# A change to a kernel

A Trainium2 kernel in Tile. Each change is traced through the code before it is run; then its result is given, and at the end why.

## The inputs

From the reference program:

~~~python
D_MODEL = 1024
BATCH = 1
SEQ = 256
DEPTH = 2
MIX_WIDTH = D_MODEL
N_DA_HEADS = 4
DA_HEAD_DIM = 64
DA_V_DIM = 2 * DA_HEAD_DIM
DA_WIDTH = N_DA_HEADS * DA_V_DIM
N_GDN_HEADS = 4
GDN_HEAD_DIM = 128
GDN_WIDTH = N_GDN_HEADS * GDN_HEAD_DIM
CONV_WIDTH = 4
GDN_CHUNK = 64
Q_BLOCK = 128
ROPE_THETA = 10000.0
DA_Q_COLS = N_DA_HEADS * 2 * DA_HEAD_DIM
DA_K_COLS = N_DA_HEADS * 2 * DA_HEAD_DIM
DA_V_COLS = DA_WIDTH
GDN_QKV_COLS = 3 * GDN_WIDTH
GDN_Z_COLS = GDN_WIDTH
GDN_A_COLS = N_GDN_HEADS
GDN_B_COLS = N_GDN_HEADS
D_IN_PROJ = DA_Q_COLS + DA_K_COLS + DA_V_COLS + GDN_QKV_COLS + GDN_Z_COLS + GDN_A_COLS + GDN_B_COLS
D_FF_DENSE = 2816
N_EXPERTS = 8
TOP_K = 2
D_FF_EXPERT = 3584
EXPERT_BLOCK = 256
N_DENSE = (DEPTH + 1) // 2
N_MOE = DEPTH // 2
DEEPNORM_ALPHA = (2.0 * DEPTH) ** 0.25
DEEPNORM_BETA = (8.0 * DEPTH) ** -0.25
LN_EPS = 1e-5
RMS_EPS = 1e-6
kernel_name = "hybrid_diffattn_gdn_deepnorm_moe"
~~~

The reference program's inputs, by name, type and shape:

~~~text
x: float32 [1, 256, 1024]
positions: int32 [1, 256]
w_in: float32 [2, 1024, 3592]
conv_w: float32 [2, 4, 1536]
a_log: float32 [2, 4]
dt_bias: float32 [2, 4]
gdn_norm_w: float32 [2, 128]
lam_q1: float32 [2, 64]
lam_k1: float32 [2, 64]
lam_q2: float32 [2, 64]
lam_k2: float32 [2, 64]
subln_w: float32 [2, 128]
w_out: float32 [2, 1024, 1024]
ln1_g: float32 [2, 1024]
ln1_b: float32 [2, 1024]
ln2_g: float32 [2, 1024]
ln2_b: float32 [2, 1024]
ffn_w_gate: float32 [1, 1024, 2816]
ffn_w_up: float32 [1, 1024, 2816]
ffn_w_down: float32 [1, 2816, 1024]
router_w: float32 [1, 1024, 8]
moe_w_gate: float32 [1, 8, 1024, 3584]
moe_w_up: float32 [1, 8, 1024, 3584]
moe_w_down: float32 [1, 8, 3584, 1024]
~~~

## The kernel

This version passes the check below. Parts that the changes do not touch are left out, as marked.

~~~python
# ... lines 1 to 3 stand in the diff
import concourse.bass as bass
import concourse.tile as tile
from concourse import mybir
from concourse._compat import with_exitstack
F32 = mybir.dt.float32
F32R = mybir.dt.float32r
I32 = mybir.dt.int32
AF = mybir.ActivationFunctionType
ALU = mybir.AluOpType
AX = mybir.AxisListType
PSUM = bass.MemoryType.PSUM
P = 128
T = 256
NB = 2
D = 1024
KD = 8
H = 4
HD = 128
FF = 2816
NE = 8
FE = 3584
ALPHA = 4.0 ** 0.25
LN_EPS = 1e-5
RMS_EPS = 1e-6
BIG = 1e30
C_ID, C_CUM, C_RANK, C_ONE, C_CAUSAL, C_DEC, C_IOTA, C_SMALL = range(8)
S_ID, S_LEV = 0, 1
C_COLS = C_SMALL * P + 32 + 6 * 32
# ... lines 32 to 37 stand in the diff
TURN = (1, 4, 2, 5, 3, 6, 7)
WB = 4
ORDER = "kkkkqvqqvvqQnmvIILbIIIIIQKKIQKQVKISVISIISVICVPPCCwCwOOOxOx"
LNEXP = "natural_log_exp_and_others"
def constants():
    import numpy as np
    i = np.arange(P)
    r, c = i[:, None], i[None, :]
    freq = np.power(np.float32(10000.0), -np.arange(0, 64, 2, dtype=np.float32) / np.float32(64.0))
    parts = [r == c, np.broadcast_to(freq[None, :], (P, 32)), r <= c, r < c, np.ones((P, P)),
             np.where(c <= r, 0.0, -BIG), np.where(r <= c, 0.0, -BIG), np.broadcast_to(c, (P, P))]
    r, c = r % 32, c[:, :32]
    parts.append(r == c)
    for lev in range(5):
        s = 1 << lev
        parts.append((r // s % 2 == 1) & (c // s == r // s - 1))
    return np.concatenate([np.asarray(p, dtype=np.float32) for p in parts], axis=1)
@with_exitstack
def trunk(ctx, tc, x, positions, w_in, conv_w, a_log, dt_bias, gdn_norm_w, lam_q1, lam_k1, lam_q2, lam_k2,
# ... lines 57 to 59 left out
    V, S, G, PE = nc.vector, nc.scalar, nc.gpsimd, nc.tensor
    cpool = ctx.enter_context(tc.tile_pool(name="cpool", bufs=1))
    ring = ctx.enter_context(tc.tile_pool(name="ring", bufs=RING))
    wpool = ctx.enter_context(tc.tile_pool(name="wpool", bufs=WB))
    xpool = ctx.enter_context(tc.tile_pool(name="xpool", bufs=1))
    ps = ctx.enter_context(tc.tile_pool(name="ps", bufs=2, space=PSUM))
    cnt = [0]
    def nm(s):
        cnt[0] += 1
        return f"{s}_{cnt[0]}"
    def bank(tag):
        return ps.tile([P, 512], F32, tag=tag, name=nm("ps_" + tag))
# ... lines 72 to 76 left out
    def pin(ins):
        return tc.keep_in_program_order(ins)
    def mm(o, lhsT, rhs, start, stop):
        return PE.matmul(o, lhsT, rhs, start=start, stop=stop, skip_group_check=True)
    def wstat(banks, wh, wl, xT, k0, nk, cols, outs):
        for f, (i, off, opens) in enumerate(outs):
            for w in (wh, wl):
                for j in range(nk):
                    k = k0 + j
                    a = w[:, j * cols + f * P:j * cols + (f + 1) * P]
                    o = banks[i][:, off:off + T]
                    x_ = xT[k // 4][:, k % 4]
                    mm(o, a, x_[:, 0], k == 0 and opens and w is wh, k == KD - 1 and w is wl)
                    if w is wh:
                        mm(o, a, x_[:, 1], False, False)
    def xt_tiles(what):
        return [xpool.tile([P, KD // 2, 2, T], F32R, tag=f"xT{i}", name=nm(what), bufs=1) for i in range(2)]
    def xstat(outs, xT, k0, nk, b, wh, wl, cols, K, kbase=0):
        n = cols // len(outs)
        for w in (wh, wl):
            for j in range(nk):
                k = k0 + j
                for c in range(2 if w is wh else 1):
                    x_ = xT[k // 4][:, k % 4, c, b * P:(b + 1) * P]
                    for i, o in enumerate(outs):
                        mm(o, x_, w[:, j * cols + i * n:j * cols + (i + 1) * n],
                           kbase + k == 0 and w is wh and c == 0, kbase + k == K - 1 and w is wl)
    def xlast(outs, xT, subs, b, K, k0=0, n0=0):
        for i, o in enumerate(outs, n0):
            for k, wh, wl in subs:
                for w in (wh, wl):
                    for c in range(2 if w is wh else 1):
                        mm(o, xT[(k - k0) // 4][:, (k - k0) % 4, c, b * P:(b + 1) * P], w[:, i * 512:(i + 1) * 512], False,
                           k == K - 1 and w is wl)
    WC, WH = 2048, 1040
    extra = []
# ... lines 113 to 115 left out
    def load(src, nk, cols, parts=1, cut=1):
        pool = extra[0] if extra and SLOTS[turn[0] % len(SLOTS)] == "x" else ring
        turn[0] += 1
        raw = pool.tile([P, WC], F32, tag="raw", name=nm("raw"))
        rv = raw[:, :nk * cols].rearrange("p (k c) -> p k c", c=cols)
        n = nk // parts
        for i in range(parts):
            m = cols // (cut if i == parts - 1 else 1)
            for c in range(0, cols, m):
                ins = nc.sync.dma_start(rv[:, i * n:(i + 1) * n, c:c + m], src[:, i * n:(i + 1) * n, c:c + m])
                if extra:
                    pin(ins)
        return raw, nk, cols
    def halves(ld, cut=1, count=2):
        raw, nk, cols = ld
        m = nk * cols // count
        for i in range(count):
            pool, size = wpool, WH
            if extra:
                turn[1] += 1
                if turn[1] % 2 == 0:
                    pool, size = extra[1], 1024
            wh = pool.tile([P, size], F32R, tag="wh", name=nm("wh"))
            wl = pool.tile([P, size], F32R, tag="wl", name=nm("wl"))
            n = m // (cut if i else 1)
# ... lines 141 to 149 stand in the diff
    def piece(src, nk, cols, parts=1, cut=1):
        return halves(load(src, nk, cols, parts, cut), cut)
    pre_ctx = ExitStack()
    pre = pre_ctx.enter_context(tc.tile_pool(name="pre", bufs=1))
    cst0 = cpool.tile([P, P + 32], F32, name="cst0")
    cst = pre.tile([P, C_COLS - P - 32], F32, name="cst")
    def cc(i):
        return cst[:, (i - 1) * P:i * P] if i else cst0[:, 0:P]
    def small(i, n=32):
        o = (C_SMALL - 1) * P + i * 32
        return cst[:, o:o + n]
    ident = cc(C_ID)
    x_tok = xpool.tile([P, NB, D], F32, tag="xtok", name="x_in", bufs=1)
    def zab_load(l, half):
        win = w_in[l].rearrange("(k p) c -> p k c", p=P)
        return [(k, load(win[:, k:k + 2, 3072:3592], 2, 520)) for k in (half * 4, half * 4 + 2)]
# ... lines 166 to 169 left out
    for b in range(NB):
        nc.sync.dma_start(x_tok[:, b], x[0, b * P:(b + 1) * P, :])
        zab0.append(zab_load(0, b))
    cw_raw = ring.tile([8, WC], F32, tag="raw", name="cw_raw")
# ... lines 174 to 181 left out
    def xt_block(xT, src, b, on_pe=True, tags=("mm", "gd")):
        for half in range(2):
            pt = bank(tags[half])
            for j in range(4):
                k = half * 4 + j
                o, i = pt[:, j * P:(j + 1) * P], src[:, k * P:(k + 1) * P]
# ... lines 188 to 191 left out
            pv = pt.rearrange("p (k t) -> p k t", t=P)
            hi = xT[half][:, :, 0, b * P:(b + 1) * P]
            S.activation(hi, pv, AF.Copy)
            lo = xT[half][:, :, 1, b * P:(b + 1) * P]
            if on_pe:
                mm(pt, negid, hi, False, True)
                S.activation(lo, pv, AF.Copy)
            else:
                V.tensor_tensor(lo, pv, hi.bitcast(F32), op=ALU.subtract)
    def lnpar(pool, g, b, l, tag="sc1", bufs=1):
        t = pool.tile([P, 2, D], F32, tag=tag, name=nm("lnp"), bufs=bufs)
# ... lines 203 to 205 left out
    def layer_norm(xt, halves, par, dst=None):
# ... lines 207 to 209 left out
        sls = [slice(h * 512, (h + 1) * 512) for h in range(2)]
        for h in range(2):
            if halves is not None:
                V.scalar_tensor_tensor(xt[:, sls[h]], xt[:, sls[h]], ALPHA, halves[h], op0=ALU.mult, op1=ALU.add)
# ... lines 214 to 217 left out
        for h, sl in enumerate(sls):
            gain, bias = (par[i][h] if isinstance(par, list) else par[:, i, sl] for i in range(2))
            V.scalar_tensor_tensor(dst[:, sl], xt[:, sl], mv[:, 0:1], gain, op0=ALU.subtract, op1=ALU.mult)
            ins = V.scalar_tensor_tensor(dst[:, sl], dst[:, sl], mv[:, 3:4], bias, op0=ALU.mult, op1=ALU.add)
        return ins
    def mixer(l, xT, mx, zab=None):
# ... lines 224 to 231 left out
        subs = [[], []]
        for half, b in (0, 0), (0, 1), (1, 0), (1, 1):
            if l == 1:
                half, b = b, half
            if not subs[half]:
                subs[half] += [(k0, wh, wl) for k0, ld in (zab[half] if zab else zab_load(l, half))
                               for _, wh, wl in halves(ld, count=1)]
            for i, (k0, wh, wl) in enumerate(subs[half]):
# ... lines 240 to 242 left out
                xstat([o[:, :260] for o in pz[b]], xT, k0, 2, b, wh, wl, 520, KD)
# ... lines 244 to 252 left out
        be, lg, e1, s1 = gt[:, 0], gt[:, 1], gt[:, 2], gt[:, 3]
        order(S.activation(be, ab[:, :, 1], AF.Exp, scale=-1.0), tables)
        V.tensor_scalar(be, be, 1.0, None, op0=ALU.add)
        V.reciprocal(be, be)
        V.tensor_tensor(s1, ab[:, :, 0], al[:, 1, l].unsqueeze(1).broadcast_to([P, NB, 4]), op=ALU.add)
        V.scalar_tensor_tensor(e1, s1, -1.0, s1, op0=ALU.mult, op1=ALU.max)
        S.activation(e1, e1, AF.Exp, scale=-1.0)
        V.tensor_scalar(s1, s1, 0.0, None, op0=ALU.max)
        V.tensor_scalar(lg, e1, 1.0, None, op0=ALU.add)
        V.scalar_tensor_tensor(e1, lg, -1.0, e1, op0=ALU.add, op1=ALU.subtract)
        S.activation(lg, lg, AF.Ln)
        V.tensor_tensor(lg, lg, e1, op=ALU.subtract)
        V.tensor_tensor(lg, lg, s1, op=ALU.add)
# ... lines 266 to 274 left out
        V.tensor_tensor(flat(et), pg[:, 8:16], flat(gs), op=ALU.subtract)
# ... lines 276 to 280 left out
        for b in range(NB):
# ... lines 282 to 284 left out
            for h in range(H):
                V.scalar_tensor_tensor(dec[:, b, h], pt[:, h * P:(h + 1) * P], gs[:, b, h:h + 1], cc(C_DEC),
                                       op0=ALU.subtract, op1=ALU.min)
# ... lines 288 to 309 left out
        def gdn_group(g, tag):
            pp = [bank(tag), bank(tag)]
            col = 1536 + 512 * g
            for half in range(2):
                for k0, wh, wl in piece(win[:, half * 4:half * 4 + 4, col:col + 512], 4, 512):
                    wstat(pp, wh, wl, xT, half * 4 + k0, 2, 512, [(f // 2, f % 2 * T, f % 2 == 0) for f in range(4)])
                    if half == 0 or k0 == 0:
                        yield
            y = gqkv[g]
            for f in range(4):
                o = pp[f // 2][:, (f % 2) * T:(f % 2 + 1) * T]
                t = cw[:, g * 4 + f, l * 4:l * 4 + 4]
                S.activation(y[:, f], o, AF.Copy, scale=t[:, 3:4])
                for s in (1, 2, 3):
                    V.scalar_tensor_tensor(y[:, f, s:], o[:, :T - s], t[:, 3 - s:4 - s], y[:, f, s:],
                                           op0=ALU.mult, op1=ALU.add)
                silu(y[:, f], y[:, f])
            yield
# ... lines 328 to 347 left out
        def with_k(y, o):
            for b in range(NB):
                pt = bank("gd")
                sl = slice(b * P, (b + 1) * P)
# ... lines 352 to 356 left out
        def with_keys():
# ... lines 358 to 364 left out
            yield
        def with_queries():
# ... lines 367 to 370 left out
            yield
        def with_values():
# ... lines 373 to 376 left out
            yield
        XT = tl([P, NB, H, P], "XT")
        def inverse():
# ... lines 380 to 421 left out
            py = bank("gd")
# ... lines 423 to 443 left out
            py = bank("gd")
# ... lines 445 to 461 left out
        def rope(pp, tT):
            for b in range(NB):
                rr = tl([P, 2, 8, 64], "rope", bufs=2)
                r, r2 = rr[:, 0], rr[:, 1]
                pv = pp[b].rearrange("p (g d) -> p g d", d=64)
# ... lines 467 to 508 left out
        def scores():
            for b in range(NB):
                W = (b + 1) * P
# ... lines 512 to 517 left out
                for h0 in range(0, H, per):
# ... lines 519 to 523 left out
                    for c in range(2):
                        hs = slice(h0, h0 + per)
                        pv = pts[c].rearrange("p (g w) -> p g w", w=W)
# ... lines 527 to 573 left out
        def scan():
            def products(*terms):
                pt = bank("gd")
                for h in range(H):
                    for i, (x_, y_) in enumerate(terms):
                        mm(pt[:, h * P:(h + 1) * P], x_[:, h], y_[:, h], h == 0 and i == 0, h == H - 1 and i == len(terms) - 1)
                return pt
# ... lines 581 to 587 left out
            normed(products((qt[:, 0], u)), rq[:, 0], "gss", 0, 1, lambda h: zs[:, 0, h])
            yield
            pu = products((XT[:, 1], vb[:, 1]), (wt, st))
            u = tl([P, H, P], "cv0")
            S.activation(flat(u), pu, AF.Copy)
            yield
            normed(products((egb, st), (qt[:, 1], u)), rq[:, 1], "gss", 1, 1, lambda h: zs[:, 1, h])
            yield
# ... lines 596 to 598 left out
        def merge(grp):
            for b in range(NB):
# ... lines 601 to 605 left out
                pv = pt.rearrange("p (k t) -> p k t", t=P)
                hi = mT[grp][:, :, 0, b * P:(b + 1) * P]
                S.activation(hi, pv, AF.Copy)
                V.tensor_tensor(mT[grp][:, :, 1, b * P:(b + 1) * P], pv, hi.bitcast(F32), op=ALU.subtract)
                yield
        def out_pieces(grp):
            for k in range(0, 4, 2):
                for k0, wh, wl in piece(wv[:, grp * 4 + k:grp * 4 + k + 2, :], 2, D):
                    yield k + k0, wh, wl
        def outs():
            acc.extend([[bank("a"), bank("a")], [bank("b"), bank("b")]])
            for k, wh, wl in out_pieces(0):
                for b in range(NB):
                    xstat(acc[b], mT, k, 1, b, wh, wl, D, KD)
                yield
# ... lines 621 to 623 left out
        for c in ORDER:
            next(steps[c])
        subs = list(out_pieces(1))
        return acc, lambda b: xlast(acc[b], mT[1:], subs, b, 4)
    def dense_ffn(i, xT, fp):
        xT, xT_rest = xT
        NF = FF // P
        wg = ffn_w_gate[i].rearrange("(k p) c -> p k c", p=P)
        wu = ffn_w_up[i].rearrange("(k p) c -> p k c", p=P)
        wd = ffn_w_down[i].rearrange("(f p) c -> p f c", p=P)
        po = [[bank("a"), bank("a")], [bank("b"), bank("b")]]
        CH = 4
        pend = []
        def down(f0, nf, hT):
            for q0 in range(0, nf, 2):
                for j, wh, wl in piece(wd[:, f0 + q0:f0 + q0 + 2, :], 2, D):
                    for b in range(NB):
                        xstat(po[b], [hT], q0 + j, 1, b, wh, wl, D, NF, f0)
        nf = NF % CH
        cols = nf * P
        hT = fp.tile([P, CH, 2, T], F32R, tag="hT", name=nm("hT"), bufs=2)
        subs = [(i, k0, wh, wl) for i, src in enumerate((wg, wu)) for k0, wh, wl in piece(src[:, :, 0:cols], KD, cols)]
        for b in range(NB):
            pf = bank(("mm", "gd")[b])
            n = 0
            for part in (2, 3):
                for sub in subs:
                    i, k0, w = sub[0], sub[1], sub[part]
                    for j in range(KD // 2):
                        for c in range(4 - part):
                            n += 1
                            mm(pf[:, i * cols:(i + 1) * cols], xT[(k0 + j) // 4][:, (k0 + j) % 4, c, b * P:(b + 1) * P],
                               w[:, j * cols:(j + 1) * cols], n == 1, n == 6 * KD)
# ... lines 657 to 664 left out
            pv = pt[:, 0:cols].rearrange("p (f t) -> p f t", t=P)
            hi = hT[:, 0:nf, 0, b * P:(b + 1) * P]
            S.activation(hi, pv, AF.Copy)
            V.tensor_tensor(hT[:, 0:nf, 1, b * P:(b + 1) * P], pv, hi.bitcast(F32), op=ALU.subtract)
        pend.append((0, nf, hT))
        for f0 in range(nf, NF, CH):
# ... lines 671 to 673 left out
            for half in range(2):
                for w, src in ((0, wg), (1, wu)):
                    for k0, wh, wl in piece(src[:, half * 4:half * 4 + 4, f0 * P:f0 * P + cols], 4, cols):
                        wstat(pf, wh, wl, xT, half * 4 + k0, 2, cols, [(f, w * T, w == 0) for f in range(nf)])
            hT = fp.tile([P, CH, 2, T], F32R, tag="hT", name=nm("hT"), bufs=2)
            for f in range(nf):
# ... lines 680 to 682 left out
                S.activation(hT[:, f, 0], sg, AF.Copy)
                V.tensor_tensor(hT[:, f, 1], sg, hT[:, f, 0].bitcast(F32), op=ALU.subtract)
            if pend:
                down(*pend.pop())
            pend.append((f0, nf, hT))
        tc.keep_in_program_order(S.preload_act_table_set(LNEXP))
        f0, nf, hT = pend.pop()
        subs = [(f0 + q0 + j, wh, wl) for q0 in range(0, nf, 2) for j, wh, wl in piece(wd[:, f0 + q0:f0 + q0 + 2, :], 2, D)]
        return po, lambda b: xlast(po[b], [hT], subs, b, NF, f0)
    def gate_pieces():
        wg = moe_w_gate[0, 0].rearrange("(k p) c -> p k c", p=P)
        return [piece(wg[:, k:k + 1, 0:CHUNK], 1, CHUNK) for k in (0, 1)]
    def enter_moe(pool, acc, last):
        par = lnpar(pool, ln1_g, ln1_b, 1)
        xs = [xpool.tile([P, 2, D], F32R, tag=f"xT{b}", name=f"xs{b}", bufs=1) for b in range(NB)]
        pl = bank("mm")
        pi = bank("mm")
        def busy(n):
            for _ in range(n):
                pin(mm(pi, ones_r, ones_r.unsqueeze(1).broadcast_to([P, 4, P]), True, True))
        def logits(b):
            xT = pool.tile([P, KD, P], F32, tag=("scr", "t2")[b], name=nm("xTf"))
            for half in range(2):
# ... lines 706 to 709 left out
                o, pv = xT[:, half * 4:half * 4 + 4], pt.rearrange("p (k t) -> p k t", t=P)
                if half and b:
                    V.tensor_copy(o, pv)
                else:
                    S.activation(o, pv, AF.Copy)
                for k in range(half * 4, half * 4 + 4):
                    mm(pl[:, b * NE:(b + 1) * NE], xT[:, k], rw[:, k], b == 0 and k == 0, k == KD - 1)
        def high(b):
            fence_high[0] = pin(S.activation(xs[b][:, 0], x_tok[:, b], AF.Copy))
        def low(b):
            pin(V.tensor_tensor(xs[b][:, 1], x_tok[:, b], xs[b][:, 0].bitcast(F32), op=ALU.subtract))
        last(0)
        layer_norm(x_tok[:, 0], acc[0], par)
        high(0)
        last(1)
        logits(0)
        first = gate_pieces()
        busy(8)
        layer_norm(x_tok[:, 1], acc[1], par)
        low(0)
        logits(1)
        busy(4)
        high(1)
        low(1)
        return xs, (pl, busy), first
    def route(pl, mp):
        pl, busy = pl
        pl = pl[:, 0:NB * NE].rearrange("p (b e) -> p b e", e=NE)
        r = mp.tile([P, 7, NB, NE], F32, name="route")
        l2, lg, s1, s2, gate, place, ahead = (r[:, i] for i in range(7))
        m = mp.tile([P, 6, NB], F32, name="rmax")
        tr = mp.tile([P, NB, NE], F32R, name="chosen")
        cm = mp.tile([P, 2, NB, NE, NE], F32, tag="hh", name="compare")
        tie = mp.tile([P, NE, NE], F32, name="tie")
        pin(V.tensor_tensor(tie, io1[:, 0:NE].unsqueeze(1).broadcast_to([P, NE, NE]),
                            io1[:, 0:NE].unsqueeze(2).broadcast_to([P, NE, NE]), op=ALU.is_lt))
        def bc(a):
            return a.unsqueeze(2).broadcast_to([P, NB, NE])
        pin(V.tensor_copy(lg, pl))
        mine, other = lg.unsqueeze(3).broadcast_to([P, NB, NE, NE]), lg.unsqueeze(2).broadcast_to([P, NB, NE, NE])
# ... lines 750 to 753 left out
        pin(V.tensor_tensor(cm[:, 1], cm[:, 1], cm[:, 0], op=ALU.add))
        pin(V.tensor_reduce(ahead, cm[:, 1], axis=AX.X, op=ALU.add))
        pin(V.tensor_scalar(tr, ahead, 2.0, None, op0=ALU.is_lt))
# ... lines 757 to 763 left out
        fence[0] = pin(V.scalar_tensor_tensor(place.rearrange("p b e -> p (b e)"), pr[:, 0:16], 1.0, tf.bitcast(F32),
                                              op0=ALU.add, op1=ALU.mult))
        count = mp.tile([P, NE], F32, name="count")
        pin(V.tensor_copy(count, pr[:, 16:24]))
        def rest():
            V.tensor_scalar(s1, ahead, 0.0, None, op0=ALU.is_equal)
            V.tensor_scalar(s2, ahead, 1.0, None, op0=ALU.is_equal)
            V.tensor_reduce(m[:, 0], lg, axis=AX.X, op=ALU.max)
            V.scalar_tensor_tensor(l2, s1, -BIG, lg, op0=ALU.mult, op1=ALU.add)
            V.tensor_reduce(m[:, 1], l2, axis=AX.X, op=ALU.max)
            V.tensor_tensor(m[:, 3], m[:, 1], m[:, 0], op=ALU.subtract)
            S.activation(m[:, 3], m[:, 3], AF.Exp)
            V.tensor_scalar(m[:, 4], m[:, 3], 1.0, None, op0=ALU.add)
            V.reciprocal(m[:, 4], m[:, 4])
            V.tensor_tensor(m[:, 5], m[:, 3], m[:, 4], op=ALU.mult)
            V.tensor_tensor(s1, s1, bc(m[:, 4]), op=ALU.mult)
            V.tensor_tensor(s2, s2, bc(m[:, 5]), op=ALU.mult)
            V.tensor_tensor(gate, s1, s2, op=ALU.add)
            if NARROW:
                return None
            top = mp.tile([1, 2], F32, name="top")
            V.tensor_reduce(top[:, 0:1], count[0:1], axis=AX.X, op=ALU.max)
            V.tensor_scalar(top[:, 0:1], top[:, 0:1], float(-P), 0.0, op0=ALU.add, op1=ALU.max)
            most = mp.tile([1, 1], I32, name="most")
            V.tensor_copy(most, top[:, 0:1])
            return most
        def order_by_count(gate):
            places, gates, index, beyond = order_by_count.tiles
            N = NE - 1
            w = mp.tile([P, 5, N], F32, name="sortw")
            cn, rk, cs, ix = (w[:, i] for i in range(4))
# ... lines 795 to 800 left out
            V.tensor_copy(cn, count[:, 1:NE])
# ... lines 802 to 804 left out
            V.tensor_tensor(sq[:, 0], sq[:, 0], sq[:, 1], op=ALU.add)
            V.tensor_reduce(rk, sq[:, 0], axis=AX.X, op=ALU.add)
            V.tensor_scalar(beyond[:, 1:NE], rk, float(NARROW), -64.0, op0=ALU.is_lt, op1=ALU.mult)
            V.tensor_scalar(beyond[:, 1:NE], beyond[:, 1:NE], float(P), None, op0=ALU.add)
            V.memset(beyond[:, 0:1], float(P))
            V.tensor_scalar(rk, rk, 1.0, None, op0=ALU.add)
            V.tensor_tensor(pm, cols(rk), rows(io1[:, 0:N]), op=ALU.is_equal)
            V.tensor_tensor(sq[:, 0], pm, cols(io1[:, 0:N]), op=ALU.mult)
            V.tensor_reduce(ix, sq[:, 0], axis=AX.X, op=ALU.add)
            V.tensor_copy(index, ix[0:1])
            for b in range(NB):
                for to, of in ((places, place), (gates, gate)):
                    V.tensor_tensor(sq[:, 0], pm, cols(of[:, b, 1:NE]), op=ALU.mult)
                    V.tensor_reduce(to[:, b, 1:NE], sq[:, 0], axis=AX.X, op=ALU.add)
            V.tensor_tensor(cn, cn, beyond[:, 1:NE], op=ALU.subtract)
            V.tensor_reduce(cs[:, 0:1], cn, axis=AX.X, op=ALU.max)
            V.tensor_scalar(cs[:, 1:2], count[:, 0:1], float(-P), 0.0, op0=ALU.add, op1=ALU.max)
            V.tensor_tensor(cs[:, 0:1], cs[:, 0:1], cs[:, 1:2], op=ALU.max)
            most = mp.tile([1, 1], I32, name="most")
            V.tensor_copy(most, cs[0:1, 0:1])
            return most
        if NARROW:
            sorted_ = mp.tile([P, 2, NB, NE], F32, name="sorted")
            order_by_count.tiles = (sorted_[:, 0], sorted_[:, 1], mp.tile([1, NE - 1], I32, name="index"),
                                    mp.tile([P, NE], F32, name="beyond"))
        return gate, place, rest, order_by_count
# ... lines 831 to 836 stand in the diff
                           bufs=1)
        def slots(Dt, job, twice=False):
            _, where, _, narrow = job
            w = 64 if narrow else P
            m = 2 if narrow and twice else 1
            return V.tensor_tensor(Dt.rearrange("p b (m s) -> p b m s", s=w),
                                   io1[:, 0:w].unsqueeze(1).unsqueeze(1).broadcast_to([P, NB, m, w]),
                                   where.unsqueeze(3).broadcast_to([P, NB, m, w]), op=ALU.is_equal)
        def dispatch(group, early=False):
            ws = [64 if job[3] else P for job in group]
            W = sum(ws)
            Dt = mp.tile([P, NB, W], F32R, tag="ys", name=nm("D"))
            for j, job in enumerate(group):
                fence[0] = pin(slots(Dt[:, :, sum(ws[:j]):sum(ws[:j + 1])], job))
            xgs = [xg_tile(job[3]) for job in group]
            def part(k):
                pt = bank("ab"[k % 2] if early else "a")
                for c in range(2):
                    for b in range(NB):
                        mm(pt[:, c * W:(c + 1) * W], xs[b][:, c, k * P:(k + 1) * P], Dt[:, b], c == 0 and b == 0,
                           c == 1 and b == 1)
                for j, xg in enumerate(xgs):
                    i = pt[:, 0:2 * W].rearrange("p (c s) -> p c s", s=W)[:, :, sum(ws[:j]):sum(ws[:j + 1])]
# ... lines 860 to 884 stand in the diff
                    mm(o[0:64], x32, parts[:, i * BANK:(i + 1) * BANK], False, False)
                return
            for i, (_, wh, wl) in enumerate(parts):
                o = outs[2 * i:2 * i + 2]
                if not narrow:
                    xstat(o, [xg[:, 0:4], xg[:, 4:8]], k, 1, 0, wh, wl, CHUNK // 2, KD)
                    continue
                x_ = xg[:, k].rearrange("p c s -> p (c s)")
# ... lines 893 to 902 stand in the diff
                if jobs[n][3]:
                    x_ = hT[:, f].rearrange("p c s -> p (c s)")
                    for w in (wh, wl):
                        for i, o in enumerate(py):
                            mm(o, x_, w[:, i * 512:(i + 1) * 512], k == 0 and w is wh, k == K - 1 and w is wl)
                else:
                    for w in (wh, wl):
                        for c_ in range(2 if w is wh else 1):
                            for i, o in enumerate(py):
                                mm(o, hT[:, f, c_], w[:, i * 512:(i + 1) * 512], k == 0 and w is wh and c_ == 0,
                                   k == K - 1 and w is wl)
        def combine(n, py, DT):
# ... lines 915 to 928 stand in the diff
            e = jobs[n][0]
            if not isinstance(e, int):
                if n not in regs:
                    regs[n] = e()
                e = regs[n]
            return (moe_w_gate, moe_w_up, moe_w_down)[i][0, e]
        def leads(banks):
            hi = slice(64, P)
            moves = []
            room = mp.tile([P, 4, BANK], F32R, tag=f"xg{(xg_turn[0] + 1) % 2}", name=nm("room"), bufs=1)
            for i, p in enumerate(banks):
                pin(S.activation(room[hi, i], p[hi, :], AF.Copy))
                moves.append(lambda o=room[hi, i], p=p: mm(p[0:64, :], shift[hi, 0:64], o, False, True))
            return moves
        def to_features(hh, narrow):
            rows = slice(0, 64) if narrow else slice(0, P)
            w = 64 if narrow else P
            nf = 512 // w
            hT = mp.tile([P, NF, 2, w], F32R, tag="hT", name=nm("hT"))
            hv = hh[rows].rearrange("s (p j) -> s j p", j=NF)
            def part(f0):
                n_ = min(nf, NF - f0)
                pt = bank("a")
# ... lines 952 to 959 stand in the diff
        groups = [[0], [1, 2], [3, 4], [5, 6], [7]] if NARROW and rest else [[n] for n in range(NE)]
        pend = None
        side = []
        tiles, steps = dispatch([jobs[n] for n in groups[0]], True)
# ... lines 964 to 1031 stand in the diff
                if c == 0:
                    py = []
                    later = []
                    side.append(lambda n=n, later=later: later.append(transposed(n)))
                else:
                    DT = later[0]
                pend = (n, c, hT, py)
        _, where, gate, _ = job
# ... lines 1040 to 1049 stand in the diff
            pin(nc.sync.dma_start(par[:, i], a[1].partition_broadcast(P)))
        gs = ring.tile([P, 2, NB, P], F32, tag="raw", name=nm("gs"))
        for b in range(NB):
            V.tensor_scalar(gs[:, 0, b], io1, where[:, b], gate[:, b], op0=ALU.is_equal, op1=ALU.mult)
        pt = bank("a")
        for b in range(NB):
            PE.transpose(pt[:, b * P:(b + 1) * P], gs[:, 0, b], ident)
        S.activation(gs[:, 1], pt[:, 0:NB * P].rearrange("p (b t) -> p b t", t=P), AF.Copy)
        sl = [slice(n * 512, (n + 1) * 512) for n in range(2)]
        hl = [hT[:, i:min(i + 4, NF)] for i in range(0, NF, 4)]
        for k, wh, wl in subs[:3]:
            xstat(py, hl, k - f0, 1, 0, wh, wl, D, FE // P, f0)
        for n in range(2):
            xlast(py[n:n + 1], hl, subs[3:], 0, FE // P, f0, n)
        ys = mp.tile([P, 2, 512], F32, tag="hh", name=nm("ys"))
        for n in range(2):
            S.activation(ys[:, n], py[n], AF.Copy)
# ... lines 1067 to 1073 left out
        st = [xpool.tile([P, 2, 6], F32, tag="lnst", name=nm("lnst"), bufs=2) for _ in range(NB)]
        mv = [xpool.tile([P, 4], F32, tag="lnmv", name=nm("lnmv"), bufs=2) for _ in range(NB)]
        for b in range(NB):
            pin(V.tensor_tensor(x_tok[:, b, sl[0]], px[0][b], x_tok[:, b, sl[0]], op=ALU.add))
            pin(V.bn_stats(st[b][:, 0], x_tok[:, b, sl[0]]))
        o = [ring.tile([P, D], F32, tag="raw", name=nm("o")) for _ in range(NB)]
        def centred(b):
            for n in range(2):
                x_ = px[1][b] if n else x_tok[:, b, sl[0]]
                pin(V.scalar_tensor_tensor(o[b][:, sl[n]], x_, mv[b][:, 0:1], par[:, 0, sl[n]],
                                           op0=ALU.subtract, op1=ALU.mult))
        def scaled(b):
            for n in range(2):
                pin(V.scalar_tensor_tensor(o[b][:, sl[n]], o[b][:, sl[n]], mv[b][:, 3:4], par[:, 1, sl[n]],
                                           op0=ALU.mult, op1=ALU.add))
                nc.sync.dma_start(out[0, b * P:(b + 1) * P, sl[n]], o[b][:, sl[n]])
        for b in range(NB):
            pin(V.bn_stats(st[b][:, 1], px[1][b]))
            pin(V.bn_aggr(mv[b][:, 0:2], st[b]))
            pin(S.activation(mv[b][:, 2:3], mv[b][:, 1:2], AF.Ln, bias=eps[:, 0:1]))
            pin(S.activation(mv[b][:, 3:4], mv[b][:, 2:3], AF.Exp, scale=-0.5))
            if b == 0:
                centred(0)
        scaled(0)
        centred(1)
# ... lines 1099 to 1105 stand in the diff
        def then():
            most = rest()
            if NARROW:
                most = order_by_count(gate)
            for b in range(NB):
                pin(S.activation(x_tok[:, b], x_tok[:, b], AF.Copy, scale=ALPHA))
            return most
        def job(e, r, places, gates, narrow=False):
            return e, places[:, :, r:r + 1], gates[:, :, r:r + 1], narrow
        every = [job(e, e, place, gate) for e in range(NE)]
        if NARROW:
            places, gates, index, beyond = (order_by_count.tiles[i] for i in range(4))
            def expert_of(r):
                return lambda: nc.values_load(index[0:1, r - 1:r], engines=(mybir.EngineType.SP,), min_val=1, max_val=NE - 1)
            jobs = every[:1] + [job(expert_of(r), r, places, gates, r <= NARROW) for r in TURN]
            most = experts(xs, jobs, mp, ring2, then, first)
        else:
            most = experts(xs, every, mp, ring2, then, first)
        n = nc.values_load(most, min_val=0, max_val=T)
        for turn_ in range(2 if NARROW else 1):
            with tc.If(n > turn_ * P):
                if turn_ or not NARROW:
                    V.tensor_scalar(place, place, float(-P), None, op0=ALU.add)
                else:
                    V.tensor_tensor(place, place, beyond.unsqueeze(1).broadcast_to([P, NB, NE]), op=ALU.subtract)
                experts(xs, every, mp, ring2, None, None)
    rot = pre.tile([P, 2, NB, 64], F32, name="rot")
    with tc.tile_pool(name="rp", bufs=1) as rp:
        idle = rp.tile([P, P], F32, name="idle")
        V.memset(idle, 0.0)
        pt = bank("a")
        for _ in range(8):
# ... lines 1138 to 1145 left out
        V.tensor_scalar(n, ang, 1.0 / (2.0 * math.pi), magic, op0=ALU.mult, op1=ALU.add)
        V.tensor_scalar(n, n, -magic, None, op0=ALU.add)
        for c in (6.25, 0.03125, 0.0019340515136718750, 2.0 * math.pi - 6.28318405151367187500):
            V.scalar_tensor_tensor(ang, n, -c, ang, op0=ALU.mult, op1=ALU.add)
# ... lines 1150 to 1153 left out
        V.tensor_scalar(n, n, -1.0, math.pi / 2, op0=ALU.mult, op1=ALU.add)
# ... lines 1155 to 1167 left out
    for i, a in enumerate((lam_q1, lam_k1, lam_q2, lam_k2)):
        pin(nc.gpsimd.dma_start(prow[:, i * 128:(i + 1) * 128], a.rearrange("l d -> (l d)").partition_broadcast(P)))
    cw = pre.tile([P, 12, 8], F32, name="cw")
    rw = cpool.tile([P, KD, NE], F32, name="rw")
# ... lines 1172 to 1176 left out
    def router_constants():
        pin(S.activation(rank_r, cc(C_RANK), AF.Copy))
        pin(S.activation(ones_r, cc(C_ONE), AF.Copy))
        if NARROW:
            pin(S.activation(shift, ident[:, 64:P], AF.Copy))
        pin(V.tensor_scalar(io1, cc(C_IOTA), 1.0, None, op0=ALU.add))
    def conv_taps():
        pt = bank("mm")
# ... lines 1185 to 1196 left out
    for l in range(2):
        with tc.tile_pool(name=f"mx{l}", bufs=1, reuse_waits="tile") as mx:
            acc, last = mixer(l, xT, mx, None if l else zab0)
            if l == 1:
                xs, pl, first = enter_moe(mx, acc, last)
            else:
                xT = finish(mx, acc, last, ln1_g, ln1_b, l)
        if l == 0:
            with tc.tile_pool(name="fp", bufs=1, reuse_waits="tile") as fp:
                xT = finish(fp, *dense_ffn(0, xT, fp), ln2_g, ln2_b, l)
    pre_ctx.close()
    with tc.tile_pool(name="ring2", bufs=RING2, reuse_waits="tile") as ring2, \
            tc.tile_pool(name="wpool2", bufs=4, reuse_waits="tile") as wpool2, \
            tc.tile_pool(name="mp", bufs=1, side="right", reuse_waits="tile") as mp:
        extra.extend([ring2, wpool2])
        turn[0] = len(first)
        moe(xs, pl, first, mp, ring2)
# ... lines 1214 to 1216 left out
def kernel(**inputs):
    import numpy as _np
    import concourse.bacc as _bacc
    import concourse.tile as _tile
    from concourse import mybir as _mybir
    from concourse.bass_utils import run_bass_kernel_spmd as _run
# ... lines 1223 to 1225 left out
    for name, a in named:
        a = _np.ascontiguousarray(a)
        arrays[f"in_{name}_dram"] = a
        args.append(nc.dram_tensor(f"in_{name}_dram", a.shape, _mybir.dt.from_np(a.dtype), kind="ExternalInput").ap())
    out = nc.dram_tensor("out_0_dram", (1, T, D), F32, kind="ExternalOutput").ap()
# ... lines 1231 to 1234 left out
~~~

## The check

Each version is built for the chip and then run in the instruction-level simulator with its race detector on. The run must end, and the outputs must be finite and agree with the reference within bounds. A version can fail by a data race, a semaphore race, a deadlock, NaN or inf, wrong values, a read of memory that it has not written, or a refusal by the build. The simulator fills memory that was never written with NaN and refuses most reads of bytes that still belong to an earlier tile. Tile gives a tile its slot at its first write; tiles of one tag take their slots in the order in which the code first writes them, while other ready work may be reordered; a deadlock over slots is found when the kernel is built. The race detector takes semaphore waits and drains, with what follows from them, as order. Queue order serves between TensorE's matmuls and transposes, except in the row-tile case below; on another engine it does not order a compute instruction's write after an earlier compute instruction's read, whatever the distance. It also counts as data races, when nothing orders them, two engines on one PSUM bank and 32-partition quadrant, reads included; two matmuls from different row tiles of one tiling mode into one bank and quadrant; and two Pool instructions in which different Q7 cores both read or both write the same 16 partitions, the cores being counted from each operand's start partition. A wait on an engine's compute instruction covers its earlier compute instructions. Most reads of SBUF or PSUM bytes last written under another tensor's name are refused, padding included.

## Change 1, to the kernel above

~~~diff
--- before.py
+++ after.py
@@ -1,3 +1,4 @@
+import collections
 import itertools
 import math
 from contextlib import ExitStack
@@ -32,6 +33,7 @@
 RING = 7
 RING2 = 1
 SLOTS = "rrrrrxrr"
+AHEAD = 3
 CHUNK = 1792
 BANK = CHUNK // 4
 NARROW = 3
@@ -141,9 +143,13 @@
             for c in range(0, m, n):
                 w = raw[:, i * m + c:i * m + c + n]
                 high = S.activation(wh[:, c:c + n], w, AF.Copy)
+                if extra:
+                    pin(high)
                 if fence_high[0] is not None:
                     order(high, fence_high[0])
                 low = V.tensor_tensor(wl[:, c:c + n], w, wh[:, c:c + n].bitcast(F32), op=ALU.subtract)
+                if extra:
+                    pin(low)
                 if fence[0] is not None:
                     order(low, fence[0])
             yield i * (nk // count), wh, wl
@@ -831,6 +837,7 @@
     def experts(xs, jobs, mp, ring2, rest, first):
         NF = CHUNK // P
         NC = FE // CHUNK
+        TAIL = 4
         def xg_tile(narrow):
             xg_turn[0] += not narrow
             return mp.tile([P, KD, 2, 64 if narrow else P], F32R, tag="xgn" if narrow else f"xg{xg_turn[0] % 2}", name=nm("xg"),
@@ -860,25 +867,21 @@
                     if early and k % 2:
                         pin(V.tensor_copy(xg[:, k], i))
                     else:
-                        S.activation(xg[:, k], i, AF.Copy)
+                        pin(S.activation(xg[:, k], i, AF.Copy))
             return xgs, [lambda k=k: part(k) for k in range(KD)]
         def as_one(xg):
             x_ = mp.tile([P, 64], F32, tag="xg32", name=nm("xg32"), bufs=2)
-            V.tensor_tensor(x_, xg[:, KD - 1, 0].bitcast(F32), xg[:, KD - 1, 1].bitcast(F32), op=ALU.add)
+            pin(V.tensor_tensor(x_, xg[:, KD - 1, 0].bitcast(F32), xg[:, KD - 1, 1].bitcast(F32), op=ALU.add))
             return x_
         def transposed(n):
             Dt = mp.tile([P, NB, P], F32R, tag="ys", name=nm("D"))
-            slots(Dt, jobs[n], True)
+            pin(slots(Dt, jobs[n], True))
             DT = mp.tile([P, NB, P], F32R, tag=f"DT{n % 2}", name=nm("DT"), bufs=1)
             pt = bank("a")
             for b in range(NB):
                 PE.transpose(pt[:, b * P:(b + 1) * P], Dt[:, b].bitcast(F32), ident)
-            V.tensor_copy(DT.rearrange("p b t -> p (b t)"), pt[:, 0:NB * P])
+            pin(V.tensor_copy(DT.rearrange("p b t -> p (b t)"), pt[:, 0:NB * P]))
             return DT
-        def in_pieces(w, c, k0=0, narrow=False):
-            for k in range(k0, KD):
-                src = w[:, k:k + 1, c * CHUNK:(c + 1) * CHUNK]
-                yield k, load(src, 1, CHUNK)[0] if narrow and k == KD - 1 else piece(src, 1, CHUNK)
         def products(outs, xg, narrow, k, parts, x32=None):
             if narrow and k == KD - 1:
                 for i, o in enumerate(outs):
@@ -893,10 +896,36 @@
                 for w in (wh, wl):
                     for j in range(2):
                         mm(o[j], x_, w[:, j * BANK:(j + 1) * BANK], k == 0 and w is wh, False)
-        def down_pieces(n, c, first=0, parts=1, cut=1):
-            wd = weights(n, 2)[c * CHUNK:(c + 1) * CHUNK].rearrange("(p j) d -> p j d", j=NF)
-            for f in range(first, NF, 2):
-                yield [(f + j, wh, wl) for j, wh, wl in piece(wd[:, f:f + 2, :], 2, D, parts, cut if f == NF - 2 else 1)]
+        def stream():
+            behind = []
+            for n in range(NE):
+                for c in range(NC):
+                    yield from ((n, 0, c, k) for k in range(KD))
+                    yield from behind[:3]
+                    yield from ((n, 1, c, k) for k in range(KD))
+                    yield from behind[3:]
+                    behind = [(n, 2, c, f) for f in range(0, NF, 2)]
+            yield from behind
+        def made(n, i, c, k):
+            cs = slice(c * CHUNK, (c + 1) * CHUNK)
+            if i == 2:
+                src = weights(n, 2)[cs].rearrange("(p j) d -> p j d", j=NF)[:, k:k + 2, :]
+                end = (n, c) == (NE - 1, NC - 1)
+                cut = 2 if end and k == NF - 2 else 1
+                return [(k + j, wh, wl) for j, wh, wl in piece(src, 2, D, 2 if end and k >= NF - TAIL else 1, cut)]
+            if first and (n, i, c) == (0, 0, 0) and k < len(first):
+                return list(first[k])
+            src = weights(n, i).rearrange("(k p) c -> p k c", p=P)[:, k:k + 1, cs]
+            if jobs[n][3] and k == KD - 1:
+                return load(src, 1, CHUNK)[0]
+            return list(piece(src, 1, CHUNK))
+        specs = stream()
+        ready = collections.deque()
+        ahead = AHEAD if extra else 1
+        def take():
+            for spec in itertools.islice(specs, ahead + 1 - len(ready)):
+                ready.append(made(*spec))
+            return ready.popleft()
         def down(subs, n, c, hT, py):
             for f, wh, wl in subs:
                 K, k = NC * NF, c * NF + f
@@ -915,14 +944,14 @@
             def part(i):
                 ys = mp.tile([P, 2, 512], F32R, tag="ys", name=nm("ys"))
                 yh, yl = ys[:, 0], ys[:, 1]
-                S.activation(yh, py[i], AF.Copy)
-                V.tensor_tensor(yl, py[i], yh.bitcast(F32), op=ALU.subtract)
+                pin(S.activation(yh, py[i], AF.Copy))
+                pin(V.tensor_tensor(yl, py[i], yh.bitcast(F32), op=ALU.subtract))
                 for b in range(NB):
                     pt = bank("a")
                     mm(pt, DT[:, b], yh, True, False)
                     mm(pt, DT[:, b], yl, False, True)
                     o = x_tok[:, b, i * 512:(i + 1) * 512]
-                    V.scalar_tensor_tensor(o, pt, jobs[n][2][:, b], o, op0=ALU.mult, op1=ALU.add)
+                    pin(V.scalar_tensor_tensor(o, pt, jobs[n][2][:, b], o, op0=ALU.mult, op1=ALU.add))
             return [lambda i=i: part(i) for i in range(2)]
         regs = {}
         def weights(n, i):
@@ -952,8 +981,8 @@
                 for f in range(n_):
                     PE.transpose(pt[:, f * w:(f + 1) * w], hv[:, f0 + f], ident[rows, rows])
                 pv = pt[:, 0:n_ * w].rearrange("p (f s) -> p f s", s=w)
-                S.activation(hT[:, f0:f0 + n_, 0], pv, AF.Copy)
-                V.tensor_tensor(hT[:, f0:f0 + n_, 1], pv, hT[:, f0:f0 + n_, 0].bitcast(F32), op=ALU.subtract)
+                pin(S.activation(hT[:, f0:f0 + n_, 0], pv, AF.Copy))
+                pin(V.tensor_tensor(hT[:, f0:f0 + n_, 1], pv, hT[:, f0:f0 + n_, 0].bitcast(F32), op=ALU.subtract))
             return hT, [lambda f0=f0: part(f0) for f0 in range(0, NF, nf)]
         def gu_banks():
             return [bank(t)[:, 0:BANK] for t in ("mm", "mm", "gd", "gd")]
@@ -964,68 +993,55 @@
         for step in steps:
             step()
         xgs = dict(zip(groups.pop(0), tiles))
-        most = rest() if rest else None
+        most = []
+        if rest:
+            side = [lambda: None] * 2 + [lambda: most.append(rest())]
         for n, job in enumerate(jobs):
             narrow = job[3]
             rows = slice(0, 64) if narrow else slice(0, P)
             xg = xgs.pop(n)
             x32 = as_one(xg) if narrow else None
-            wg, wu = (weights(n, i).rearrange("(k p) c -> p k c", p=P) for i in range(2))
             for c in range(NC):
+                def project(banks, start):
+                    moves = ()
+                    for k in range(KD):
+                        parts = take()
+                        if narrow and k == KD - 1:
+                            moves = leads(banks)
+                        products(banks, xg, narrow, k, parts, x32)
+                        if side and k >= start:
+                            side.pop(0)()
+                    while side:
+                        side.pop(0)()
+                    return moves
+                def more(times=1):
+                    for _ in range(times if pend else 0):
+                        down(take(), *pend)
                 banks = gu_banks()
-                for k, f in enumerate(first or ()):
-                    products(banks, xg, narrow, k, f)
-                downs = down_pieces(pend[0], pend[1]) if pend else iter(())
-                subs, moves = None, ()
-                for sub in in_pieces(wg, c, len(first or ()), narrow):
-                    if narrow and sub[0] == KD - 1:
-                        subs = next(downs, None)
-                        moves = leads(banks)
-                    products(banks, xg, narrow, *sub, x32)
-                    if side and sub[0]:
-                        side.pop(0)()
-                first = None
+                moves = project(banks, 1)
                 fence[0] = fence_high[0] = None
-                while side:
-                    side.pop(0)()
                 hh = mp.tile([P, CHUNK], F32, tag="hh", name=nm("hh"))
                 if pend and not pend[3]:
                     pend[3].extend([bank("b"), bank("b")])
-                def more(subs=None):
-                    subs = subs or next(downs, None)
-                    if subs:
-                        down(subs, *pend)
-                more(subs)
+                more()
                 for move in moves:
                     move()
-                more()
                 for i, p in enumerate(banks):
                     pin(S.activation(hh[rows, i * BANK:(i + 1) * BANK], p[rows, :], AF.Silu))
-                more()
+                more(2)
                 banks = gu_banks()
                 if c == NC - 1 and groups and n + 1 not in xgs:
                     group = groups.pop(0)
                     tiles, side = dispatch([jobs[g] for g in group])
                     xgs.update(zip(group, tiles))
-                subs, moves = None, ()
-                for sub in in_pieces(wu, c, 0, narrow):
-                    if narrow and sub[0] == KD - 1:
-                        subs = next(downs, None)
-                        moves = leads(banks)
-                    products(banks, xg, narrow, *sub, x32)
-                    if side:
-                        side.pop(0)()
-                while side:
-                    side.pop(0)()
-                more(subs)
+                moves = project(banks, 0)
+                more()
                 for move in moves:
                     move()
-                more()
                 for i, p in enumerate(banks):
                     h = hh[rows, i * BANK:(i + 1) * BANK]
                     pin(V.tensor_tensor(h, h, p[rows, :], op=ALU.mult))
-                for subs in downs:
-                    down(subs, *pend)
+                more(3)
                 hT, side = to_features(hh, narrow)
                 if pend and pend[1] == NC - 1:
                     side += combine(pend[0], pend[3], DT)
@@ -1040,10 +1056,8 @@
         while side:
             side.pop(0)()
         f0 = c * NF
-        TAIL = 4
-        for subs in itertools.islice(down_pieces(n, c), (NF - TAIL) // 2):
-            down(subs, *pend)
-        subs = [(f0 + f, wh, wl) for subs in down_pieces(n, c, NF - TAIL, 2, 2) for f, wh, wl in subs]
+        more((NF - TAIL) // 2)
+        subs = [(f0 + f, wh, wl) for _ in range(TAIL // 2) for f, wh, wl in take()]
         extra.clear()
         par = ring.tile([P, 2, D], F32, tag="raw", name=nm("par"))
         for i, a in enumerate((ln2_g, ln2_b)):
@@ -1099,7 +1113,7 @@
         scaled(1)
         for b in range(NB):
             pin(S.activation(x_tok[:, b, sl[1]], px[1][b], AF.Copy))
-        return most
+        return most[0] if most else None
     xg_turn = [0]
     def moe(xs, pl, first, mp, ring2):
         gate, place, rest, order_by_count = route(pl, mp)
~~~

### Trace

1. The diff, hunk by hunk.
- Import of `collections`; `AHEAD = 3`.
- `halves`: with `extra` filled, `high` and `low` are pinned (tags `wh`/`wl`).
- `experts`: `TAIL = 4` moves up.
- `dispatch`, `as_one`, `transposed`, `combine` and `to_features`: copies become pinned (tags `xg*`, `xg32`, `ys`, `DT*`, `hT`, `xtok`, banks `a` and `b`). `in_pieces` goes.
- `down_pieces` is replaced by `stream`, `made`, `take` and a deque `ready`.
- `rest()` moves from before the loop into `side`.
- `project` and `more` replace the two projection loops and `downs`.
- The tail uses `more` and `take`; `most` becomes a list.

2. Does the order of `stream` match the order of the takes? With `CHUNK = 1792`, NF = 14 and NC = 2, so one down chunk is 7 pieces. Per chunk the stream gives 8 gate pieces, `behind[:3]`, 8 up pieces, `behind[3:]` (4).
- The loop takes 8 in `project(banks, 1)`, 1 in `more()`, 2 in `more(2)`, 8 in `project(banks, 0)`, 1 in `more()` and 3 in `more(3)`: 8, 3, 8, 4.
- In the first chunk `behind` is empty and `range(times if pend else 0)` runs zero times.
- A middle chunk, n=3 c=0, takes the seven pieces of (2, 2, 1, f), with `pend` = (2, 1, ...).
- After the last chunk 7 remain: `more((NF - TAIL) // 2)` takes 5 and the tail takes 2, giving four entries, as `subs[:3]` and `subs[3:]` need.
The sequences agree on every trip.

3. Do the values have the right form? `made` returns a list of `(k0, wh, wl)` for gate and up, which `products` enumerates; for a narrow job at k = 7 it returns the raw tile, and `products` slices `parts[:, i * BANK:...]` there. Both test `jobs[n][3]`. For downs, `k + j` with j = 0, 1 gives f. The last chunk gets `parts` 2 from k = 10 and `cut` 2 at k = 12, as the removed call had. `list(first[k])` runs the generators of `gate_pieces` once, for k = 0 and 1 of job 0; the overflow call passes `None`. Shapes and indices hold.

4. Can four pieces in flight run out of weight slots? `turn[1]` alternates `wpool` (`WB = 4`) and `wpool2` (4), so a two-half piece takes one slot of each: eight slots carry four pieces.
- Take 0 makes specs 0 to 3 and fills all eight.
- Take 1 finds three ready and makes spec 4, which needs spec 0's slots; `products` for spec 0 stands before take 1.
- Take t makes t+3 and needs t-1, whose matmuls are already written, in `project` and in `more` alike.
- A narrow raw piece takes no such slot, which only adds slack.
- At the end `islice` finds no further spec, so two tail pieces are held while nothing new is asked for.
- In the overflow pass `extra` is empty, so `ahead` is 1: two pieces, four halves, four slots of `wpool`. An `If` body starts a fresh deque.
Written order therefore always frees a slot before its next tenant.

5. Can a raw tile held for a narrow k = 7 block the loads? `ring` has 7 slots and `ring2` has 1, cycling over eight loads by `SLOTS`. Spec s, loaded at take s-3, is read at take s; the one slot of `ring2` comes round with spec s+8, loaded at take s+5. The reader is written long before that; in `ring` the held tile keeps one slot of seven while three further specs are loaded.

6. Can the new pins close a cycle? Each pinned copy keeps its written place, and `order(high, fence_high[0])` and `order(low, fence[0])` point to instructions written earlier. Step 4 shows that written order releases every weight slot in time. The one-slot tags need the same test.
- `room`: job 0 takes `xg1` (turn 1), job 2 takes `xg0` (turn 2). Job 1's `room` uses `xg1`, after job 0's last up product. Job 4's tile then takes `xg1` in job 2, after job 1's moves.
- `ys`: the D tile of `dispatch` is read in the drained `side` steps before `combine` writes.
- `xg32` is read at the k = 7 products of its own job; it has two buffers.
All edges run forward.

7. Is anything used before the delayed `rest()`? `side` is two empty steps plus `rest`; `project(banks, 1)` pops at k = 1, 2, 3, so it runs at k = 3 of job 0's first gate.
- `index` is read by `values_load` from `weights(n, ...)` for n ≥ 1; specs of n = 1 come within three takes of job 0's last chunk.
- Sorted `places` are first read by `dispatch` of [1, 2], at job 0, c = 1. `DT` of job 0 uses `place`, done in `route`.
- The ALPHA scaling of `x_tok` precedes the first `combine`, in job 1; `xs` was formed earlier in `enter_moe`.
- `hh` is first made for the expert after that project, so a sort scratch under that tag would still precede it. Lines 795 to 800 and 802 to 804 are left out; the printed operations there are VectorE on SBUF.
Every reader follows its writer.

8. Python scoping: could `project` see a stale `side`, or `more` a stale `pend`? Both are variables of `experts` read through the closure, not assigned inside the helpers; reassignment by `dispatch` and `to_features` is seen. `more` after the loop reads the last `pend`, whose list `py` was extended when c = 0's downs ran. `most[0]` exists for the call with `rest`; the overflow call returns `None`, unused.

9. PSUM: do `leads` and the last products collide? ScalarE reads `p[hi, :]`, partitions 64 to 127; the following matmuls write `o[0:64]`. The Trainium skill's PSUM page says that different quadrants of one bank may be used at once. Banks `mm` and `gd` each hold two gate banks; the `SiLU` reads them in written order before `gu_banks` asks again, and side work asks for new banks of tag `a` only. The accumulation starts, `k == 0 and w is wh` for narrow gates, are unaltered.

10. Weighing: no printed access is left without its writer, and no slot is asked for before its release. The riskiest new access is the wh/wl tile made three pieces ahead; it is closed by `islice(specs, ahead + 1 - len(ready))` with four plus four slots. The remaining doubt is in the unprinted sort lines and in how pins meet scheduling. The forecast is a pass.

Verdict before the run: it passes the check (chance of passing: 85 in 100).

### Result

The version passed the check. It also gave the right result on a Trainium2 chip.

## Why change 1 passed

A near version deadlocked:

~~~text
DeadlockException: Deadlock detected!
Tile ps_mm_2918_14834 (needed by I-14848, InstMatmult from kernel.py::82) is waiting for a slot of tag 'mm' of pool 'ps' (bufs=2); all of that tag's slots are held by ps_mm_2858_14619, ps_mm_2859_14620.
Tile ps_gd_2920_14836 (needed by I-14854, InstMatmult from kernel.py::82) is waiting for a slot of tag 'gd' of pool 'ps' (bufs=2); all of that tag's slots are held by ps_gd_2860_14621, ps_gd_2861_14622.
Tile wh_2913_14809 (needed by I-14811, InstActivation from kernel.py::145) is waiting for a slot of tag 'wh' of pool 'wpool' (bufs=4); all of that tag's slots are held by wh_2903_14765, wh_2905_14769, wh_2908_14787, wh_2910_14791.
[cut]
~~~

From that version to this one:

~~~diff
--- before.py
+++ after.py
@@ -922,6 +922,7 @@
         specs = stream()
         ready = collections.deque()
+        ahead = AHEAD if extra else 1
         def take():
-            for spec in itertools.islice(specs, AHEAD + 1 - len(ready)):
+            for spec in itertools.islice(specs, ahead + 1 - len(ready)):
                 ready.append(made(*spec))
             return ready.popleft()
~~~

The riskiest place is the overflow pass under `tc.If`. The first `experts` call ends with `extra.clear()`, so the second draws weights from `wpool` alone: four `wh` slots, two per piece. `ahead = AHEAD if extra else 1` limits it to two pieces. The first pass has eight slots for four.

The near version always kept three pieces ahead. In its message, `ps_mm_2858` to `ps_gd_2861` are one `gu_banks()` call. The 56 names up to `ps_mm_2918` fit eleven five-name pieces plus `hh`, so these are the first gate banks of that pass. By the last gate take, up pieces 0, 1 and 2 had therefore been made. Pieces 0 and 1 hold the four `wh` slots, and `wh_2913` of piece 2 waits for them. Their matmuls need the new banks, and those need the Silu reads of the gate banks. The Silu is pinned and written after I-14811, the copy into `wh_2913`, which likely closes the cycle; the message does not name that edge.

With `ahead` 1, the last gate take makes only up piece 0, whose slots come from gate piece 6, already multiplied in written order. The rule comes from the code and the message: a copy written before the pinned bank release must not need slots freed only after it.

The trace in hindsight. The forecast was right. Step 4 decided it: it tests `extra` empty, finds "`ahead` is 1: two pieces, four halves, four slots of `wpool`", and so covers exactly the line that the near version lacked. Recounted, the 8, 3, 8, 4 takes, the four plus four slots and the 5 and 2 tail takes agree with the code. Step 10 names the `islice` line with "four plus four slots" and leaves the overflow limit to step 4. Step 7 leans partly on left-out sort lines, and step 10 left open how pins meet scheduling; the pass settles both for the build and the simulator, and the chip gave the right result.

To carry over. When a change makes weight tiles several pieces ahead, count the slots for every call of the function, including a later call after a second pool has been withdrawn. Check that no copy made ahead needs a slot freed only by matmuls waiting on PSUM banks that a pinned, later-written read must release.
